# A change to a kernel

A Trainium2 kernel in Tile. Each change is traced through the code before it is run; then its result is given, and at the end why.

## The inputs

From the reference program:

~~~python
D_MODEL = 1024
BATCH = 1
SEQ = 256
DEPTH = 2
HEAD_DIM = 64
ROPE_THETA = 10000.0
RET_HEADS = 4
RET_DK = 64
RET_DV = 64
RET_CHUNK = 128
SWA_Q_HEADS = 6
SWA_KV_HEADS = 2
SWA_WINDOW = 128
SWA_BLOCK = 128
MLA_HEADS = 6
MLA_Q_RANK = 384
MLA_KV_RANK = 256
MLA_NOPE = 64
MLA_ROPE = 32
MLA_V = 64
MLA_BLOCK = 128
RET_W = RET_HEADS * RET_DV
SWA_W = SWA_Q_HEADS * HEAD_DIM
MLA_W = MLA_HEADS * MLA_V
D_MIX = RET_W + SWA_W + MLA_W
IN_SIZES = (
    RET_HEADS * RET_DK,
    RET_HEADS * RET_DK,
    RET_W,
    RET_W,
    SWA_Q_HEADS * HEAD_DIM,
    SWA_KV_HEADS * HEAD_DIM,
    SWA_KV_HEADS * HEAD_DIM,
    MLA_Q_RANK,
    MLA_KV_RANK,
    MLA_ROPE,
)
IN_COLS = sum(IN_SIZES)
N_EXPERTS = 16
N_GROUPS = 4
EXPERTS_PER_GROUP = N_EXPERTS // N_GROUPS
TOP_K = 2
D_EXPERT = 256
DEEPNORM_ALPHA = (2 * DEPTH) ** 0.25
DEEPNORM_BETA = (8 * DEPTH) ** -0.25
LN_EPS = 1e-5
RMS_EPS = 1e-6
NEG_INF = -1e30
DEPTH_2 = 1
N_ATTN_HEADS = 8
ATTN_WIDTH = N_ATTN_HEADS * HEAD_DIM
def setup_inputs(seed=0):
    out = dict(first_inputs(seed))
    for name, value in second_inputs(seed + 1).items():
        if name != "x":
            out[name + "_2"] = value
    return out
def setup_inputs(seed=0):
    import zlib
    import numpy as np
    out = dict(_drawn_inputs(seed))
    spreads = {}
    factors = {'ret_gn_w': 8.0,
     'swa_sinks': 8.0,
     'mla_q_norm_w': 5.343,
     'mla_kv_norm_w': 5.265,
     'norm1_g_2': 4.31,
     'conv_b_2': 6.33,
     'b_rg_2': 38.221,
     'b_ig_2': 32.626,
     'q_norm_g_2': 8.0,
     'k_norm_g_2': 8.0,
     'norm2_g_2': 9.439}
    for name, (base, spread) in spreads.items():
        noise = np.random.default_rng([zlib.crc32(name.encode()), seed]).standard_normal(out[name].shape)
        drawn = base * np.exp(spread * noise) if base else spread * noise
        out[name] = __import__('jax').numpy.asarray(drawn.astype(out[name].dtype))
    for name, factor in factors.items():
        out[name] = (out[name] * factor).astype(out[name].dtype)
    return out
~~~

## The kernel

This version passes the check below. Parts that the changes do not touch are left out, as marked.

~~~python
import math
from contextlib import ExitStack, nullcontext
import numpy as np
import concourse.bass as bass
import concourse.tile as tile
from concourse import mybir
from concourse._compat import with_exitstack
F32 = mybir.dt.float32
F32R = mybir.dt.float32r
BF = mybir.dt.bfloat16
I32 = mybir.dt.int32
AF = mybir.ActivationFunctionType
OP = mybir.AluOpType
AX = mybir.AxisListType
PSUM = bass.MemoryType.PSUM
P = 128
S = 256
D = 1024
KD = 8
DEPTH = 2
ALPHA = (2 * DEPTH) ** 0.25
LN_EPS = 1e-5
RMS_EPS = 1e-6
NEG = -1e30
CAP = 32
NE = 16
LIMIT = CAP
NU, NV, NH = 25, 17, 10
POOL_LO = {("wo", 2): (0, 2, 4, 6)}
HP = 100
DEEP = 2
ZB = "AB"
LOADS = 2
# ... lines 34 to 39 stand in the diff
def _constants():
    cols = []
    def put(name, a):
        a = np.asarray(a, np.float64).reshape(P, -1)
        CST[name] = (sum(c.shape[1] for c in cols), a.shape[1])
        cols.append(a)
    r = np.arange(P)
    put("ident", np.eye(P))
    pos = np.arange(S, dtype=np.float64)
    def ang(d):
        inv = 10000.0 ** (-np.arange(0, d, 2, dtype=np.float64) / d)
        return pos[:, None] * inv[None, :]
    a32 = ang(32)
    c32 = np.concatenate([np.cos(a32), np.cos(a32)], 1)
    s32 = np.concatenate([-np.sin(a32), np.sin(a32)], 1)
    ii, jj = r[:, None], r[None, :]
    put("cos32", c32.reshape(2, P, 32).transpose(1, 0, 2))
    put("sin32", s32.reshape(2, P, 32).transpose(1, 0, 2))
    put("cosT", np.tile(c32.T, (4, 1)))
    put("sinT", np.tile(s32.T, (4, 1)))
    a64 = ang(64).reshape(2, P, 32).transpose(1, 0, 2)
    put("cos64", np.cos(a64))
    put("sin64", np.sin(a64))
    lg = np.log(1.0 - 2.0 ** (-5.0 - np.arange(4, dtype=np.float64)))
    rel = np.arange(S)[None, :] - r[:, None]
# ... lines 65 to 71 stand in the diff
    r = np.arange(P)
    ii, jj = r[:, None], r[None, :]
    return np.concatenate([np.where(jj > ii, NEG, 0.0), np.where(jj <= ii, NEG, 0.0), np.where(ii >= jj, NEG, 0.0),
                           np.where(ii < jj, 1.0, 0.0)], 1).astype(np.float32)
_constants()
N_CST = sum(n for _, n in CST.values())
@with_exitstack
def tile_hybrid(ctx: ExitStack, tc: tile.TileContext, A, out, taps=None):
    nc = tc.nc
    PE, ACT, DVE, POOL = nc.tensor, nc.scalar, nc.vector, nc.gpsimd
# ... lines 82 to 84 left out
    sp = pool("sp", 1)
# ... lines 86 to 89 left out
    def st(shape, dt, tag, bufs=1):
        count[0] += 1
        name = f"{tag}_{count[0]}"
        if tag not in SIZES:
            return sp.tile(shape, dt, tag=tag, name=name, bufs=bufs)
        n, bufs = SIZES[tag]
        t = sp.tile([P, n], dt, tag=tag, name=name, bufs=bufs)
        dims = shape[1:]
        v = t[:, :math.prod(dims)]
        if len(dims) > 1:
            names = "abcd"[:len(dims)]
            v = v.rearrange(f"p ({' '.join(names)}) -> p {' '.join(names)}", **dict(zip(names, dims)))
        return v
    def bank(which):
        count[0] += 1
        p = psA if which == "A" else psB
        return p.tile([P, 512], F32, tag="ps" + which, name=f"ps{which}_{count[0]}")
    def dma(out_, in_):
        ins = nc.sync.dma_start(out=out_, in_=in_)
        if ORD:
            tc.keep_in_program_order(ins)
        return ins
    def late(ins):
        tc.keep_in_program_order(ins)
    def tap(name, aps):
# ... lines 115 to 121 stand in the diff
        k0 = 0
        for u, n in enumerate(ks):
            plan.append(((name, u), rows(ap, k0, n), n, ap.shape[-1]))
            k0 += n
    def plan_quad(l, q, part):
        es = range(4 * q, 4 * q + 4)
        for u in range(4 if part == "g" else 2):
            for e in es:
                if part == "g":
                    ap = rows(A["exp_w_gate_up"][l, e], 2 * u, 2)
                else:
                    ap = rows(A["exp_w_down"][l, e], 0, 2)[:, :, u * 512:u * 512 + 512]
                plan.append(((part, l, e, u), ap, 2, 512))
    for l in range(DEPTH):
        w = A["w_in"][l]
        planned(("c0", l), w[:, 0:512], (2,) * 4)
        planned(("c1", l), w[:, 512:832], (3, 3, 2))
        planned(("c4", l), w[:, 832:1344], (2,) * 4)
        planned(("uqn", l), A["mla_w_uq"][l][:, :384], (2, 1))
        planned(("uqr", l), A["mla_w_uq"][l][:, 384:], (2, 1))
        planned(("ukv", l), A["mla_w_ukv"][l], (1, 1))
        planned(("c2", l), w[:, 1344:1856], (2,) * 4)
        planned(("c3", l), w[:, 1856:2368], (2,) * 4)
        planned(("wo", l), A["w_out"][l], (1,) * 8)
        spare |= set(range(len(plan) + MOE_U, len(plan) + MOE_U + MOE_V))
        for q in range(5):
            if q < 4:
# ... lines 149 to 155 stand in the diff
        plan.append(((("wo", 2), u), rows(A["w_out_2"][0], ORDER2[u], 1), 1, D))
    for g in range(17):
        if g < 16:
            planned(("up", g), A["w_up_2"][0][:, g * 256:(g + 1) * 256], (4, 4))
        if g:
            planned(("dn", g - 1), A["w_down_2"][0][(g - 1) * 256:g * 256, :], (1, 1))
    loaded = []
    taken = [0]
    ahead = [10]
# ... lines 165 to 172 stand in the diff
            loaded.append(t)
    def take(name):
        assert plan[taken[0]][0] == name, (plan[taken[0]][0], name)
        t = loaded[taken[0]] if taken[0] < len(loaded) else None
        taken[0] += 1
        pump()
        if t is None:
            t = loaded[taken[0] - 1]
        loaded[taken[0] - 1] = None
        return t
    ready = {}
    def unit_hi(name):
        raw = take(name)
        _, a, b = raw.shape
        hi, lo = st([P, a, b], F32R, "u"), st([P, a, b], F32R, "u")
        ready[name] = raw, hi, lo
        return ACT.copy(hi, raw)
    def unit_lo(name, eng):
        raw, hi, lo = ready[name]
        eng.tensor_tensor(lo, raw, hi.bitcast(F32), op=OP.subtract)
    def unit(name):
        if name not in ready:
            unit_hi(name)
            unit_lo(name, POOL if name[0] in POOL_LO and name[1] in POOL_LO[name[0]] else DVE)
        _, hi, lo = ready.pop(name)
        return [(hi[:, j, :], lo[:, j, :]) for j in range(hi.shape[1])]
    def units(name, n, prep=None):
        for u in range(n):
            if prep:
                prep(u)
            for w in unit((name, u)):
                yield w
# ... lines 205 to 226 left out
    ident = cv("ident")
# ... lines 228 to 235 left out
    nones = cpool.tile([P, P], F32, tag="nones", name="nones")
# ... lines 237 to 246 left out
    def bcast_row(src, n, tag):
        t = st([P, n], F32, tag)
        dma(t, src.partition_broadcast(P))
        return t
# ... lines 251 to 260 left out
        POOL.tensor_scalar(rbias, rbias, 0.5, None, op0=OP.add)
# ... lines 262 to 264 left out
    def router_constants():
        ps = bank("B")
        for k in range(KD):
            PE.matmul(ps[:, :4 * NE], nones, rwg[:, k].rearrange("p n e -> p (n e)"), start=k == 0, stop=k == KD - 1)
        pv = ps[:, :4 * NE].rearrange("p (n e) -> p n e", n=4)
        ACT.activation(rwb, pv[:, 2:4], AF.Copy, scale=-1.0)
        DVE.scalar_tensor_tensor(rwg[:, :, 0:2], pv[:, None, 0:2].to_broadcast([P, KD, 2, NE]), 1.0 / D, rwg[:, :, 0:2],
                                 op0=OP.mult, op1=OP.add)
    def rpow(dst, src):
        n = src.shape[-1]
        POOL.tensor_tensor(dst, src, mhalf[:, :n], op=OP.pow)
    def split_out(dst_hi, dst_lo, src):
        ACT.copy(dst_hi, src)
        DVE.tensor_tensor(dst_lo, src, dst_hi.bitcast(F32), op=OP.subtract)
    def transposed(src, i, emit):
        for hf in range(2):
            ps = bank("B")
            for b in range(4):
                k = hf * 4 + b
                PE.transpose(ps[:, b * P:(b + 1) * P], src[:, k * P:(k + 1) * P], ident)
            emit(hf, i, ps.rearrange("p (b t) -> p b t", b=4))
    def new_T():
        t = [(st([P, 4, S], F32R, "v"), st([P, 4, S], F32R, "v")) for _ in range(2)]
        return t, [(t[k // 4][0][:, k % 4, :], t[k // 4][1][:, k % 4, :]) for k in range(KD)]
    def make_xT(src, i, t):
        def emit(hf, i, ps):
            d = (slice(None), slice(None), slice(i * P, (i + 1) * P))
            split_out(t[hf][0][d], t[hf][1][d], ps)
        transposed(src, i, emit)
    def mm3(ps, a, b, first, last, **kw):
        (ah, al), (bh, bl) = a, b
        PE.matmul(ps, ah, bh, start=first, stop=False, **kw)
        PE.matmul(ps, ah, bl, start=False, stop=False, **kw)
        PE.matmul(ps, al, bh, start=False, stop=last, **kw)
    def tk(x, i):
# ... lines 300 to 310 stand in the diff
        kw = dict(skip_group_check=True)
        for k, w in enumerate(units(name, nu)):
            for f in range(nf):
                mm3(res[f // 2][:, (f % 2) * S:(f % 2 + 1) * S], cl(w, f * P, f * P + P), xT[k],
                    k == 0 and f % 2 == 0, k == KD - 1 and f % 2 == 1, **kw)
        for f2, ps in enumerate(res):
            emit(f2, ps.rearrange("p (f t) -> p f t", f=2))
    def out_proj(mixT, name, order, held, region=None, hook=None):
        acc = [[bank("A") for _ in range(2)] for _ in range(2)]
        ws = []
        def go(i, n, w, hfs=(0, 1)):
            for hf in hfs:
                mm3(acc[i][hf], tk(mixT[order[n]], i), cl(w, hf * 512, hf * 512 + 512), n == 0, n == KD - 1)
        for n, w in enumerate(units(name, KD)):
            if n < KD - held:
                go(0, n, w)
                go(1, n, w)
            else:
                ws.append((n, w))
        if hook:
            pump(AHEAD_MOE)
        with region or nullcontext():
            for i in range(2):
                for hf in range(2):
                    for n, w in ws:
                        go(i, n, w, (hf,))
                    if hook:
                        hook(i, hf, acc)
        return acc
    HALF = [slice(0, 512), slice(512, 1024)]
    def residual(dst, resid, scale, acc, hf):
        c = HALF[hf]
        if scale == 1.0:
            DVE.tensor_tensor(dst[:, c], acc[hf], resid[:, c], op=OP.add)
        else:
            DVE.scalar_tensor_tensor(dst[:, c], resid[:, c], scale, acc[hf], op0=OP.mult, op1=OP.add)
    def ln_scale(bs):
        mv = st([P, 2], F32, "bn_m", 2)
        rs = st([P, 2], F32, "bn_r", 2)
        DVE.bn_aggr(mv, bs)
        POOL.tensor_scalar(rs[:, 0:1], mv[:, 1:2], LN_EPS, None, op0=OP.add)
        rpow(rs[:, 1:2], rs[:, 0:1])
        return mv[:, 0:1], rs[:, 1:2]
    def ln_stats(r):
        bs = st([P, 2, 6], F32, "bn_s", 2)
        for hf in range(2):
            DVE.bn_stats(bs[:, hf, :], r[:, HALF[hf]])
        return ln_scale(bs)
    def rms_scale(r):
        jk = st([P, 1024], F32, "v")
        ss = st([P, 3], F32, "rms_s", 2)
        ACT.activation(jk, r, AF.Square, accum_out=ss[:, 0:1])
        POOL.tensor_scalar(ss[:, 1:2], ss[:, 0:1], 1.0 / D, RMS_EPS, op0=OP.mult, op1=OP.add)
        rpow(ss[:, 2:3], ss[:, 1:2])
        return ss[:, 2:3]
    def rms_apply(r, scale, g):
        o = st([P, D], F32, "v")
        for c in HALF:
            DVE.scalar_tensor_tensor(o[:, c], r[:, c], scale, g[:, c], op0=OP.mult, op1=OP.mult)
        return o
    BLK = (slice(0, 128), slice(128, 384))
    def softmax_p(s, scale, sink):
# ... lines 373 to 382 left out
        for i in range(2):
            ACT.activation(p[:, BLK[i]], s[:, BLK[i]], AF.Exp, bias=nm[:, i:i + 1], scale=scale,
                           accum_out=sm[:, i:i + 1])
# ... lines 386 to 393 left out
    def transposed_p(p):
        ps = bank("B")
        pT = st([P, 384], F32, "h")
        for b in range(3):
            PE.transpose(ps[:, b * P:(b + 1) * P], p[:, b * P:(b + 1) * P], ident)
        ACT.copy(pT, ps[:, :384])
        return pT
    def weighted_v(pTs, vs, dst):
        ps = bank("B")
        for blk in range(2):
            for n in range(2):
                r = slice(64 * n, 64 * n + 64)
# ... lines 406 to 409 left out
        split_out(dst[0], dst[1], ps[:, :S])
    def run_heads(heads):
        ps, pTs = [], []
        for n in range(len(heads) + 1):
            if n < len(heads):
                ps.append(heads[n][0]())
            if n:
                pTs.append(transposed_p(ps[n - 1]))
                if n % 2 == 0:
                    weighted_v(pTs[-2:], [heads[n - 2][1], heads[n - 1][1]], heads[n - 1][2])
    def mix_layer(l, xT, prep=None):
        _, mix = new_T()
        prm = prms.pop()
        cqg, ckg, gnw = prm[:, 0:384], prm[:, 384:640], prm[:, 640:896]
        snk, nsnk = prm[:, 896:902], prm[:, 902:908]
        late(POOL.tensor_scalar(nsnk, snk, -1.0, None, op0=OP.mult))
        svm = st([P, 1024], F32, "v")
# ... lines 427 to 433 stand in the diff
            jk = st([P, 384], F32, "h")
            ACT.activation(jk, c0[i][:, :384], AF.Square, accum_out=ss[i][:, 0:1])
            POOL.tensor_scalar(ss[i][:, 2:3], ss[i][:, 0:1], 1.0 / 384, RMS_EPS, op0=OP.mult, op1=OP.add)
            rpow(ss[i][:, 4:5], ss[i][:, 2:3])
            ACT.copy(sv[:, i, :], c0[i][:, 384:512])
            DVE.scalar_tensor_tensor(cn[i][:, :384], c0[i][:, :384], ss[i][:, 4:5], cqg, op0=OP.mult, op1=OP.mult)
        c1 = tok_proj(xT, ("c1", l), 3, 320)
        for i in range(2):
            jk = st([P, 256], F32, "h")
            ACT.activation(jk, c1[i][:, :256], AF.Square, accum_out=ss[i][:, 1:2])
            POOL.tensor_scalar(ss[i][:, 3:4], ss[i][:, 1:2], 1.0 / 256, RMS_EPS, op0=OP.mult, op1=OP.add)
            rpow(ss[i][:, 5:6], ss[i][:, 3:4])
# ... lines 446 to 451 left out
            POOL.tensor_tensor(krt[:, i, 32:96].rearrange("p (a c) -> p a c", a=2),
                               kt[:, None, 0, :].to_broadcast([P, 2, 32]),
                               kt[:, None, 1, :].to_broadcast([P, 2, 32]), op=OP.add)
        cq = [st([P, 3, S], F32R, "v") for _ in range(2)]
        ck = [st([P, 2, S], F32R, "h") for _ in range(2)]
        for dst, d0, k0, n in ((cq, 0, 0, 2), (cq, 2, 2, 1), (ck, 0, 3, 2)):
            ps = bank("B")
            for k in range(n):
                for i in range(2):
                    PE.transpose(ps[:, k * S + i * P:k * S + (i + 1) * P], cn[i][:, (k0 + k) * P:(k0 + k + 1) * P], ident)
            split_out(dst[0][:, d0:d0 + n, :], dst[1][:, d0:d0 + n, :], ps[:, :n * S].rearrange("p (k t) -> p k t", k=n))
# ... lines 463 to 511 left out
        ps = bank("B")
# ... lines 513 to 608 left out
        DVE.reduce_sum(mu, ro8, axis=AX.X)
# ... lines 610 to 612 left out
        DVE.reduce_sum(va, o2, axis=AX.X)
# ... lines 614 to 617 left out
        DVE.tensor_tensor(ov, ov, rg, op=OP.mult)
# ... lines 619 to 625 left out
    def router(l, mix, X, gb):
        zT = [st([P, 4, S], F32, "v") for _ in range(2)]
        Z = [st([P, D], F32, "v") for _ in range(2)]
        bs = [st([P, 2, 6], F32, "bn_s", 2) for _ in range(2)]
        cnt = st([P, 4], F32, "ro_cn", 2)
        zhl, sel1, gat, stats = [], [], [], []
        T2 = range(2)
        def tl(tag, n=NE, dt=F32):
            return [st([P, n], dt, "ro_" + tag, 2) for _ in T2]
        lt, th, bi, sc, m8, rep, m8b = tl("lt"), tl("th"), tl("bi"), tl("sc"), tl("m8", 8), tl("rep", 8), tl("m8b", 8)
        eq, vr, sel, selB, ga, pos, gsum = (tl("eq", 4), tl("vr"), tl("sel"), tl("selB", dt=BF), tl("gat"), tl("pos"),
# ... lines 637 to 654 left out
        def normed(i):
            mean, rstd = stats[i]
# ... lines 657 to 693 left out
            DVE.tensor_tensor(sl, pos[i][:, :, None].to_broadcast(big), cv("slot")[:, None, :].to_broadcast(big),
                              op=OP.is_equal)
# ... lines 696 to 703 left out
        XG, X1 = [], []
# ... lines 705 to 712 left out
        def scaled(dst, k, ps, eng):
            g, b = lnT[:, 0, l, k:k + 1], lnT[:, 1, l, k:k + 1]
            if eng is DVE:
                DVE.tensor_scalar(dst, ps, g, b, op0=OP.mult, op1=OP.add)
            else:
                ACT.activation(dst, ps, AF.Identity, scale=g, bias=b)
        def second_half():
# ... lines 720 to 740 left out
        with tc.manual_schedule(engines={PE.engine, ACT.engine, DVE.engine, POOL.engine}):
# ... lines 742 to 750 left out
            pump(MOE_U + MOE_V)
            chosen(1)
            for i in T2:
                later = []
                for n in range(KD // 2):
                    ps = bank("AB"[n % 2])
                    for j in range(2):
                        gather(0, i, 2 * n + j, ps[:, j * SW:(j + 1) * SW])
                    for j in range(2):
                        later.append((XG[n][:, j, i, :], 2 * n + j, ps[:, j * SW:(j + 1) * SW]))
                    if i == 0:
                        if n < 3:
                            for a in later:
                                scaled(*a, ACT)
# ... lines 765 to 769 left out
                    else:
                        for a, eng in zip(later, (DVE, ACT)):
                            scaled(*a, eng)
                        later = []
                for a in later:
                    scaled(*a, DVE)
            sg = [st([P, NE, CAP], F32, "h") for _ in T2]
            for i in T2:
                POOL.tensor_tensor(sg[i], sel1[i].bitcast(F32), ga[i][:, :, None].to_broadcast([P, NE, CAP]), op=OP.mult)
            cint = st([P, 1], I32, "ro_ci")
# ... lines 780 to 786 stand in the diff
        for i in range(2):
            ps = bank("B")
            for q in range(4):
                PE.transpose(ps[:, q * P:(q + 1) * P], sg[i][:, 4 * q:4 * q + 4].rearrange("p e s -> p (e s)"), ident)
            pv = ps.rearrange("p (q t) -> p q t", q=4)
            DVE.reduce_sum(gsl[:, i], pv, axis=AX.X)
            DVE.tensor_scalar(back[:, i], pv, 0.0, None, op0=OP.not_equal)
        DVE.tensor_scalar(gsl, gsl, 0.5, None, op0=OP.mult)
        return gsl, back
    def swiglu(hp, gate, a):
        th = st([P, 256], F32, "h")
        ACT.activation(th, hp[:, 0:256], AF.Tanh, scale=0.5)
        DVE.scalar_tensor_tensor(th, th, 1.0, hp[:, 0:256], op0=OP.add, op1=OP.mult)
        DVE.scalar_tensor_tensor(a, hp[:, 256:512], gate, th, op0=OP.mult, op1=OP.mult)
    def transposed_a(a):
        ps = bank("B")
        aT = st([P, 2, P], F32, "h")
        for k in range(2):
# ... lines 805 to 811 stand in the diff
            for u in range(4):
                w = [take(("g", l, 4 * q + e, u)) for e in range(4)]
                for j in range(2):
                    k = 2 * u + j
                    for i in T2:
                        for e in range(4):
                            c = (4 * (q % 2) + e) * CAP
                            PE.matmul(hp[i][32 * e:32 * e + 32, :], XG[u][:, j, i, c:c + CAP], w[e][:, j, :],
                                      start=k == 0, stop=k == KD - 1)
            return hp
        def gated(q, hp):
            a = [st([P, 256], F32, "h") for _ in T2]
# ... lines 824 to 845 stand in the diff
        for q in range(4):
            if q == LOADS:
                loads()
            b = gated(q + 1, up(q + 1)) if q < 3 else None
# ... lines 850 to 872 stand in the diff
                    dma(wd[u], ed[:, u:u + 1, :])
                for i in range(2):
                    t = slice(i * P, (i + 1) * P)
                    hp = bank("B")
                    for k in range(KD):
                        PE.matmul(hp, xF[k // 4][:, k % 4, t], wg[k // 2][:, k % 2, :], start=k == 0, stop=k == KD - 1)
                    a = st([P, 256], F32, "h")
                    gh = st([P, 1], F32, "e_g", 2)
                    DVE.tensor_scalar(gh, gat[i][:, 0:1], 0.5, None, op0=OP.mult)
                    swiglu(hp, gh, a)
                    aT = transposed_a(a)
                    for c in HALF:
# ... lines 885 to 944 stand in the diff
        for n, nm in enumerate(("q_norm_g_2", "k_norm_g_2")):
            for b in range(2):
                late(dma(qg[64 * b:64 * b + 64, n:n + 1], A[nm].rearrange("o d -> d o")))
        late(POOL.memset(spl[:, 4], 1.0 / 19))
        POOL.tensor_scalar(qg[:, 0:1], qg[:, 0:1], 0.125, None, op0=OP.mult)
        lp = st([P, 4, 8], F32, "lrup")
        late(dma(lp, A["lru_p"]))
# ... lines 952 to 954 left out
        ACT.activation(spl[:, 2], spl[:, 1], AF.Exp, scale=-1.0)
        DVE.tensor_scalar(spl[:, 3], spl[:, 2], 2.0, None, op0=OP.add)
# ... lines 957 to 959 left out
        for c in (17, 15, 13, 11, 9, 7, 5, 3, 1):
            POOL.tensor_tensor(spl[:, 4], spl[:, 4], spl[:, 3], op=OP.mult)
            POOL.tensor_scalar(spl[:, 4], spl[:, 4], 1.0 / c, None, op0=OP.add)
# ... lines 963 to 965 left out
        POOL.tensor_tensor(spl[:, 4], spl[:, 4], spl[:, 0], op=OP.add)
# ... lines 967 to 970 left out
    tt, xT = new_T()
    def first_x(n):
        d = (slice(None), slice(2 * (n % 2), 2 * (n % 2) + 2), slice(None))
        split_out(tt[n // 2][0][d], tt[n // 2][1][d], xT0[n])
    for l in range(DEPTH):
        pump(AHEAD_MIX)
        mix = mix_layer(l, xT, first_x if l == 0 else None)
        if l == 0:
            X = [st([P, D], F32, "v") for _ in range(2)]
            for i in range(2):
# ... lines 981 to 1012 stand in the diff
            for k in range(2, -1, -1):
                d = 3 - k
                DVE.scalar_tensor_tensor(u[:, c, d:], u0[:, c, :S - d], lp[:, c, k:k + 1], u[:, c, d:],
                                         op0=OP.mult, op1=OP.add)
        gw = st([P, 8, P], F32, "v")
        POOL.memset(gw, 0.0)
        for n, nm in enumerate(("w_rg_2", "w_ig_2")):
            for b in range(2):
                dma(gw[64 * b:64 * b + 64, 4 * n:4 * n + 4, 64 * b:64 * b + 64],
                    A[nm][0].rearrange("(c b) i o -> b i c o", b=2)[b])
        gt = [st([P, 4, S], F32, "v") for _ in range(2)]
        def gate(n):
            for c2_ in range(2):
                ps = bank("B")
# ... lines 1027 to 1029 left out
                for f in range(2):
                    c = 2 * c2_ + f
                    ACT.activation(gt[n][:, c, :], ps[:, f * S:(f + 1) * S], AF.Tanh, bias=hb[:, c, n:n + 1], scale=0.5)
        qT = st([P, 4, S], F32, "v")
        kz = [st([P, 4, S], F32, "v") for _ in range(2)]
        POOL.memset(kz[0][64:128], 0.0)
        POOL.memset(kz[1][0:64], 0.0)
        def normed_heads(name):
            ps2 = tok_proj(hT, (name, 2), 4, 512)
            ns = []
            for i in range(2):
                sq = st([P, 512], F32, "h")
# ... lines 1042 to 1049 stand in the diff
                ns.append(qn)
            return ns
        def turned_heads(name, ns):
            for i in range(2):
                ps = bank("B")
                for b in range(4):
                    PE.transpose(ps[:, b * P:(b + 1) * P], ns[i][:, b * P:(b + 1) * P], ident)
                pb = ps.rearrange("p (b t) -> p b t", b=4)
                t = slice(i * P, (i + 1) * P)
                if name == "q":
                    ACT.activation(qT[:, :, t], pb, AF.Copy, scale=qg[:, 0:1])
                else:
                    for b in range(2):
                        r = slice(64 * b, 64 * b + 64)
# ... lines 1064 to 1067 left out
        for c in range(4):
            DVE.tensor_scalar(gt[0][:, c, :], gt[0][:, c, :], 1.0, spl[:, 5, c:c + 1], op0=OP.add, op1=OP.mult)
        mt, mix = new_T()
        aa, a2 = st([P, 4, S], F32, "v"), st([P, 4, S], F32, "v")
        ACT.activation(aa, gt[0], AF.Exp)
        ACT.activation(gt[0], gt[0], AF.Tanh, scale=-1.0)
        ACT.activation(a2, aa, AF.Square)
        DVE.scalar_tensor_tensor(a2, a2, 1.0, gt[0], op0=OP.add, op1=OP.mult)
        DVE.scalar_tensor_tensor(gt[1], gt[1], 1.0, u, op0=OP.add, op1=OP.mult)
        lru_act = ACT.activation(a2, a2, AF.Sqrt)
        DVE.scalar_tensor_tensor(gt[1], gt[1], 0.5, a2, op0=OP.mult, op1=OP.mult)
        for c in range(4):
            DVE.tensor_tensor_scan(u[:, c, :], aa[:, c, :], gt[1][:, c, :], 0.0, op0=OP.mult, op1=OP.add)
# ... lines 1081 to 1087 stand in the diff
                          mybir.DependencyReason.DATA), reason="its table is another")
        def gelu():
            ge = st([P, 4, S], F32, "v")
            ACT.activation(ge, gx, AF.Square)
            DVE.tensor_scalar(ge, ge, 0.044715, 1.0, op0=OP.mult, op1=OP.add)
            POOL.tensor_tensor(ge, ge, gx, op=OP.mult)
            DVE.tensor_scalar(ge, ge, -27.0, None, op0=OP.max)
            with tc.issue_after(both.ins):
                ACT.activation(ge, ge, AF.Exp, scale=-2.0 * math.sqrt(2.0 / math.pi))
            ACT.activation(ge, ge, AF.Ln, bias=1.0)
            ACT.activation(ge, ge, AF.Exp, scale=-1.0)
            POOL.tensor_tensor(ge, ge, gx, op=OP.mult)
            DVE.tensor_tensor(aa, ge, u, op=OP.mult)
            split_out(mt[1][0], mt[1][1], aa)
            tap("lru", [m[0].bitcast(F32) for m in mix[4:8]])
# ... lines 1103 to 1105 left out
        def head(h):
            f, kk = h // 2, kz[h % 2][:, h // 2, :]
            z = bank(ZB[h % len(ZB)])
# ... lines 1109 to 1114 left out
            with tc.issue_after(both.ins):
                ACT.activation(ab, ab, AF.Exp, scale=-1.0)
            ACT.activation(ab, ab, AF.Ln, bias=1.0)
            DVE.scalar_tensor_tensor(ab, z[:, :384], 0.0, ab, op0=OP.max, op1=OP.add)
            return z, ab
        def head_w(z, sps):
            PE.matmul(z[:, 0:S], cv("ntri"), sps[:, 0:S], start=False, stop=False, **kw)
            PE.matmul(z[:, P:S], nones, sps[:, S:384], start=False, stop=False, **kw)
# ... lines 1123 to 1126 left out
        zs, ws = [], []
        for n in range(8 + DEEP):
            if n < 8:
                with first():
                    zs.append(head(n))
            if n == GELU:
                gelu()
            h = n - DEEP
            if h >= 0:
                with first():
                    ws.append(head_w(*zs[h]))
                if h % 2:
                    weighted_v(ws[-2:], [lambda j, h=h_: v[:, j, h * 64:(h + 1) * 64] for h_ in (h - 1, h)],
# ... lines 1140 to 1146 stand in the diff
    X2 = []
    for i in range(2):
        X2.append(st([P, D], F32, "v"))
        for hf in range(2):
            residual(X2[i], X[i], 1.0, acc[i], hf)
        make_xT(rms_apply(X2[i], rms_scale(X2[i]), ng), i, tt)
    tap("x3", X2)
    pump(AHEAD_MLP)
    acc = [[bank("A") for _ in range(2)] for _ in range(2)]
    def mlp_up(g, ws):
        ps = bank("B")
        for k, w in enumerate(ws):
            for f in range(2):
                mm3(ps[:, f * S:(f + 1) * S], cl(w, f * P, f * P + P), hT[k], k == 0 and f == 0, k == KD - 1 and f == 1,
                    skip_group_check=True)
        return ps
    def mlp_act(ps):
# ... lines 1164 to 1167 left out
        DVE.tensor_tensor(rl, rl, rl, op=OP.mult)
        split_out(uh, ul, rl)
        return uh, ul
    def mlp_down(g, uT, ws):
        for i in range(2):
            for f in range(2):
                for hf in range(2):
                    mm3(acc[i][hf], tk((uT[0][:, f, :], uT[1][:, f, :]), i), cl(ws[f], hf * 512, hf * 512 + 512),
                        g == 0 and f == 0, g == 15 and f == 1)
    uw = list(units(("up", 0), 2))
    ps = mlp_up(0, uw)
# ... lines 1179 to 1191 left out
        for hf in range(2):
# ... lines 1193 to 1224 left out
def kernel(**inputs):
# ... lines 1226 to 1229 left out
    aps = {n[3:-5]: nc.dram_tensor(n, a.shape, mybir.dt.from_np(a.dtype), kind="ExternalInput").ap()
# ... lines 1231 to 1236 left out
~~~

## The check

Each version is built for the chip and then run in the instruction-level simulator with its race detector on. The run must end, and the outputs must be finite and agree with the reference within bounds. A version can fail by a data race, a semaphore race, a deadlock, NaN or inf, wrong values, a read of memory that it has not written, or a refusal by the build. The simulator fills memory that was never written with NaN and refuses most reads of bytes that still belong to an earlier tile. Tile gives a tile its slot at its first write; tiles of one tag take their slots in the order in which the code first writes them, while other ready work may be reordered; a deadlock over slots is found when the kernel is built. The race detector takes semaphore waits and drains, with what follows from them, as order. Queue order serves between TensorE's matmuls and transposes, except in the row-tile case below; on another engine it does not order a compute instruction's write after an earlier compute instruction's read, whatever the distance. It also counts as data races, when nothing orders them, two engines on one PSUM bank and 32-partition quadrant, reads included; two matmuls from different row tiles of one tiling mode into one bank and quadrant; and two Pool instructions in which different Q7 cores both read or both write the same 16 partitions, the cores being counted from each operand's start partition. A wait on an engine's compute instruction covers its earlier compute instructions. Most reads of SBUF or PSUM bytes last written under another tensor's name are refused, padding included.

## Change 1, to the kernel above

~~~diff
--- before.py
+++ after.py
@@ -34,6 +34,7 @@
 GELU = 1
 MOE_U, MOE_V = 25, 7
 ORD = 0
+BY_TILE = True
 ORDER2 = (4, 5, 6, 7, 0, 1, 2, 3)
 AHEAD_MIX, AHEAD_MOE, AHEAD_IF, AHEAD_MLP = 12, 24, 14, 7
 CST = {}
@@ -65,7 +66,7 @@
     dec = np.stack([np.where(rel >= 0, np.exp(np.maximum(rel, 0) * g), 0.0) * 0.125 for g in lg], 1)
     put("decay", dec)
     put("ntri", np.where(ii >= jj, -1.0, 0.0))
-    put("slot", np.tile(np.arange(CAP) - 10000.0, (P, 1)))
+    put("slot", np.tile(np.where(np.arange(CAP) < LIMIT, np.arange(CAP) - 10000.0, 1.0), (P, 1)))
     return np.concatenate(cols, 1).astype(np.float32)
 MASKS = ("m_causal", "m_prev", "m_stick", "before")
 def _masks():
@@ -115,7 +116,7 @@
         if taps and name in taps:
             for n, a in enumerate(aps):
                 dma(taps[name][:, n, :], a)
-    plan, fences, spare = [], [], set()
+    plan, spare = [], set()
     def rows(ap, k0, n):
         return ap[k0 * P:(k0 + n) * P, :].rearrange("(j p) c -> p j c", p=P)
     def planned(name, ap, ks):
@@ -149,7 +150,6 @@
                 plan_quad(l, q, "g")
             if q:
                 plan_quad(l, q - 1, "d")
-        fences.append(len(plan))
     for n, c in (("vv", 1024), ("xl", 1536), ("k", 512), ("q", 0), ("gl", 2048)):
         planned((n, 2), A["w_in_2"][0][:, c:c + 512], (2,) * 4)
     for u in range(8):
@@ -165,8 +165,7 @@
     def pump(n=None):
         if n is not None:
             ahead[0] = n
-        stop = fences[0] + AHEAD_IF if fences else len(plan)
-        while len(loaded) < min(len(plan), stop, taken[0] + ahead[0]):
+        while len(loaded) < min(len(plan), taken[0] + ahead[0]):
             _, ap, a, b = plan[len(loaded)]
             t = st([P, a, b], F32, "v" if len(loaded) in spare else "u")
             dma(t, ap)
@@ -300,11 +299,18 @@
         return x[0][:, i * P:(i + 1) * P], x[1][:, i * P:(i + 1) * P]
     def cl(w, a, b):
         return w[0][:, a:b], w[1][:, a:b]
-    def tok_proj(xT, name, nu, n, prep=None):
+    def tok_proj(xT, name, nu, n, prep=None, by_tile=False):
         res = [bank("A") for _ in range(2)]
-        for k, w in enumerate(units(name, nu, prep)):
+        ws = units(name, nu, prep)
+        if by_tile:
+            ws = list(ws)
             for i in range(2):
-                mm3(res[i][:, :n], tk(xT[k], i), w, k == 0, k == KD - 1)
+                for k, w in enumerate(ws):
+                    mm3(res[i][:, :n], tk(xT[k], i), w, k == 0, k == KD - 1)
+        else:
+            for k, w in enumerate(ws):
+                for i in range(2):
+                    mm3(res[i][:, :n], tk(xT[k], i), w, k == 0, k == KD - 1)
         return res
     def chan_proj(xT, name, nu, nf, emit):
         res = [bank("A") for _ in range(nf // 2)]
@@ -427,7 +433,7 @@
         sv = svm[:, :256].rearrange("p (i c) -> p i c", i=2)
         mv = svm[:, 256:].rearrange("p (i c) -> p i c", i=2)
         with (tc.manual_schedule(engines={ACT.engine, DVE.engine}) if prep else nullcontext()):
-            c0 = tok_proj(xT, ("c0", l), 4, 512, prep)
+            c0 = tok_proj(xT, ("c0", l), 4, 512, prep, BY_TILE and l > 0)
         cn = [st([P, 640], F32, "v") for _ in range(2)]
         ss = [st([P, 6], F32, "ml_s", 2) for _ in range(2)]
         for i in range(2):
@@ -780,7 +786,7 @@
             DVE.tensor_tensor(cnt[:, 2:3], cnt[:, 0:1], cnt[:, 1:2], op=OP.max)
             DVE.tensor_copy(cint, cnt[:, 2:3])
         most = nc.values_load(cint[0:1, 0:1], min_val=0, max_val=S)
-        return X1, XG, second_half, sg, ga, most
+        return X1, XG, second_half, sg, (ga, pos, most)
     def way_back(sg):
         gsl = st([P, 2, 4], F32, "ro_gsl")
         back = st([P, 2, 4, P], F32R, "v")
@@ -805,7 +811,7 @@
             PE.transpose(ps[:, k * P:(k + 1) * P], a[:, k * P:(k + 1) * P], ident)
         ACT.copy(aT, ps[:, :256].rearrange("p (k s) -> p k s", k=2))
         return aT
-    def experts(l, XG, second_half, sg, loads):
+    def experts(l, X1, XG, second_half, sg, route, loads, gb2):
         T2 = range(2)
         def up(q):
             hp = [bank("B") for _ in T2]
@@ -824,22 +830,37 @@
             for i in T2:
                 swiglu(hp[i], gsl[:, i, q:q + 1], a[i])
             return a
+        def product(w, aT):
+            yp = bank("B")
+            for k in range(2):
+                for e in range(4):
+                    PE.matmul(yp[32 * e:32 * e + 32, :], aT[:, k, 32 * e:32 * e + 32], w[e][:, k, :], start=k == 0, stop=k == 1)
+            y = [st([P, 512], F32R, "h") for _ in T2]
+            split_out(y[0], y[1], yp)
+            return y
+        def returned(q, i, hf, y):
+            for n in T2:
+                PE.matmul(acc[i][hf], back[:, i, q, :], y[n], start=q == 0 and n == 0, stop=q == 3 and n == 1)
         def down(q, a):
             aT = [transposed_a(a[i]) for i in T2]
-            for hf in range(2):
+            for hf in T2:
                 w = [take(("d", l, 4 * q + e, hf)) for e in range(4)]
-                ys = []
+                ys = [product(w, aT[i]) for i in T2]
                 for i in T2:
-                    yp = bank("B")
-                    for k in range(2):
-                        for e in range(4):
-                            PE.matmul(yp[32 * e:32 * e + 32, :], aT[i][:, k, 32 * e:32 * e + 32], w[e][:, k, :],
-                                      start=k == 0, stop=k == 1)
-                    ys.append([st([P, 512], F32R, "h") for _ in range(2)])
-                    split_out(ys[i][0], ys[i][1], yp)
-                for i in T2:
-                    for n in range(2):
-                        PE.matmul(acc[i][hf], back[:, i, q, :], ys[i][n], start=q == 0 and n == 0, stop=q == 3 and n == 1)
+                    returned(q, i, hf, ys[i])
+        def last(w, a, begin, middle):
+            aT = [transposed_a(a[i]) for i in T2]
+            order = [(i, hf) for i in T2 for hf in T2]
+            ys = []
+            for n in range(6):
+                if n < 4:
+                    ys.append(product(w[order[n][1]], aT[order[n][0]]))
+                if n > 1:
+                    i, hf = order[n - 2]
+                    returned(3, i, hf, ys[n - 2])
+                    begin(i, hf)
+                    if hf:
+                        middle(i)
         hp = up(0)
         gsl, back = way_back(sg)
         a = gated(0, hp)
@@ -850,23 +871,31 @@
             if q == 0:
                 second_half()
                 acc = [[bank("A") for _ in range(2)] for _ in range(2)]
-            down(q, a)
-            a = b
-        return acc
-    def moe_dense(l, acc, X, gat, most):
+            if q == 2:
+                moe_dense(l, X1, *route)
+                pump(AHEAD_IF)
+            if q < 3:
+                down(q, a)
+                a = b
+        w = [[take(("d", l, 12 + e, hf)) for e in range(4)] for hf in T2]
+        norm = second_norm(l, X1, acc, gb2)
+        with tc.manual_schedule(engines={ACT.engine, DVE.engine, POOL.engine}):
+            next(norm)
+            last(w, a, *next(norm))
+            return next(norm)
+    def moe_dense(l, X, gat, pos, most):
         with tc.If(most > LIMIT):
             xF = [st([P, 4, S], F32, "v") for _ in range(2)]
-            R = [st([P, D], F32, "v") for _ in range(2)]
             def emit(hf, i, ps):
                 ACT.copy(xF[hf][:, :, i * P:(i + 1) * P], ps)
             for i in range(2):
                 transposed(X[i], i, emit)
-                DVE.memset(R[i], 0.0)
+                DVE.scalar_tensor_tensor(gat[i], pos[i], LIMIT - 10000.0, gat[i], op0=OP.is_ge, op1=OP.mult)
             with tc.For_i(0, NE, 1) as e:
                 eg = A["exp_w_gate_up"][l, bass.ds(e, 1)].rearrange("o (j p) c -> p (o j) c", p=P)
                 ed = A["exp_w_down"][l, bass.ds(e, 1)].rearrange("o (j p) c -> p (o j) c", p=P)
-                wg = [st([P, 2, 512], F32, "u") for u in range(4)]
-                wd = [st([P, 1, D], F32, "u") for u in range(2)]
+                wg = [st([P, 2, 512], F32, "v") for u in range(4)]
+                wd = [st([P, 1, D], F32, "v") for u in range(2)]
                 for u in range(4):
                     dma(wg[u], eg[:, 2 * u:2 * u + 2, :])
                 for u in range(2):
@@ -885,60 +914,62 @@
                         yp = bank("B")
                         for k in range(2):
                             PE.matmul(yp, aT[:, k, :], wd[k][:, 0, c], start=k == 0, stop=k == 1)
-                        DVE.tensor_tensor(R[i][:, c], R[i][:, c], yp, op=OP.add)
+                        DVE.scalar_tensor_tensor(X[i][:, c], yp, 1.0 / ALPHA, X[i][:, c], op0=OP.mult, op1=OP.add)
                     nx = st([P, NE], F32, "ro_nx", 2)
                     DVE.tensor_copy(nx[:, 0:NE - 1], gat[i][:, 1:NE])
                     DVE.tensor_copy(nx[:, NE - 1:NE], gat[i][:, 0:1])
                     DVE.tensor_copy(gat[i], nx)
-            for i in range(2):
-                for hf in range(2):
-                    DVE.tensor_copy(acc[i][hf], R[i][:, HALF[hf]])
-    def second_norm(X1, acc, gb, ng, nxt):
+    def second_norm(l, X1, acc, gb):
+        nxt = ("c0", l + 1) if l < DEPTH - 1 else ("vv", 2)
+        final = l == DEPTH - 1
         tt, xT = new_T()
         r = [st([P, D], F32, "v") for _ in range(2)]
-        X, N, stats = [], [], []
+        o = [st([P, D], F32, "v") for _ in range(2)]
+        bs = [st([P, 2, 6], F32, "bn_s", 2) for _ in range(2)]
+        stats = [None, None]
+        g, b = gb[3:5] if final else gb[0:2]
         late(unit_hi((nxt, 0)))
+        unit_lo((nxt, 0), POOL)
         unit_hi((nxt, 1))
-        def begin(i):
-            for hf in range(2):
-                residual(r[i], X1[i], ALPHA, acc[i], hf)
-            stats.append(ln_stats(r[i]))
+        unit_lo((nxt, 1), POOL)
+        yield
+        def begin(i, hf):
+            residual(r[i], X1[i], ALPHA, acc[i], hf)
+            DVE.bn_stats(bs[i][:, hf, :], r[i][:, HALF[hf]])
         def middle(i):
-            X.append(st([P, D], F32, "v"))
-            for c in HALF:
-                DVE.scalar_tensor_tensor(X[i][:, c], r[i][:, c], stats[i][0], gb[0][:, c], op0=OP.subtract, op1=OP.mult)
-        def end(i):
-            for c in HALF:
-                DVE.scalar_tensor_tensor(X[i][:, c], X[i][:, c], stats[i][1], gb[1][:, c], op0=OP.mult, op1=OP.add)
-        begin(0)
-        middle(0)
-        unit_lo((nxt, 1), POOL)
-        end(0)
-        if ng is None:
-            unit_lo((nxt, 0), DVE)
-            make_xT(X[0], 0, tt)
-            begin(1)
-            middle(1)
-            unit_hi((nxt, 2))
-            unit_lo((nxt, 2), DVE)
-            end(1)
-            make_xT(X[1], 1, tt)
-            unit_hi((nxt, 3))
-            unit_lo((nxt, 3), DVE)
-        else:
-            scale = rms_scale(X[0])
-            unit_lo((nxt, 0), DVE)
-            begin(1)
-            make_xT(rms_apply(X[0], scale, ng), 0, tt)
-            middle(1)
-            unit_hi((nxt, 2))
-            end(1)
-            scale = rms_scale(X[1])
-            unit_lo((nxt, 2), DVE)
-            make_xT(rms_apply(X[1], scale, ng), 1, tt)
-            unit_hi((nxt, 3))
-            unit_lo((nxt, 3), DVE)
-        return X, xT
+            stats[i] = ln_scale(bs[i])
+            if i == 0:
+                unit_hi((nxt, 2))
+                unit_lo((nxt, 2), POOL)
+            for hf, c in enumerate(HALF):
+                DVE.scalar_tensor_tensor(o[i][:, c], r[i][:, c], stats[i][0], g[:, c], op0=OP.subtract, op1=OP.mult)
+                DVE.scalar_tensor_tensor(o[i][:, c], o[i][:, c], stats[i][1], b[:, c], op0=OP.mult, op1=OP.add)
+                ps = bank("B")
+                for n in range(4):
+                    k = hf * 4 + n
+                    PE.transpose(ps[:, n * P:(n + 1) * P], o[i][:, k * P:(k + 1) * P], ident)
+                d = (slice(None), slice(None), slice(i * P, (i + 1) * P))
+                split_out(tt[hf][0][d], tt[hf][1][d], ps.rearrange("p (b t) -> p b t", b=4))
+            if i == 0:
+                unit_hi((nxt, 3))
+                unit_lo((nxt, 3), DVE)
+        yield begin, middle
+        if not final:
+            yield o, xT, None
+        sc = []
+        for i in range(2):
+            mean, rstd = stats[i]
+            t = st([P, 4], F32, "rms_s", 2)
+            sc.append(t)
+            POOL.tensor_scalar(t[:, 3:4], mean, -1.0, rstd, op0=OP.mult, op1=OP.mult)
+            ACT.activation(r[i], r[i], AF.Identity, scale=rstd, bias=t[:, 3:4])
+            for n, op in enumerate((OP.mult, OP.add)):
+                POOL.tensor_tensor(r[i], r[i], gb[n], op=op)
+            ACT.activation(o[i], r[i], AF.Square, accum_out=t[:, 0:1])
+            POOL.tensor_scalar(t[:, 1:2], t[:, 0:1], 1.0 / D, RMS_EPS, op0=OP.mult, op1=OP.add)
+            rpow(t[:, 2:3], t[:, 1:2])
+            POOL.tensor_scalar(t[:, 3:4], t[:, 2:3], t[:, 2:3], 1.0 / 64, op0=OP.mult, op1=OP.mult)
+        yield r, xT, sc
     def second_params():
         qg = st([P, 2], F32, "qkg")
         spl = st([P, 6, 4], F32, "spl")
@@ -981,32 +1012,40 @@
                 dma(X[i], A["x"][i * P:(i + 1) * P, :])
             router_constants()
         gb = [bcast_row(A[n][l], D, "v") for n in ("ln1_g", "ln1_b")]
-        X, XG, second_half, sg, gat, most = router(l, mix, X, gb)
+        X, XG, second_half, sg, route = router(l, mix, X, gb)
         if l == DEPTH - 1:
             params = second_params()
         gb2 = []
         def loads():
             gb2[:] = [bcast_row(A[n][l], D, "v") for n in ("ln2_g", "ln2_b")]
-            if l == DEPTH - 1:
-                gb2.append(bcast_row(A["norm1_g_2"][0], D, "v"))
-            else:
+            if l < DEPTH - 1:
                 load_prm(l + 1)
-        acc = experts(l, XG, second_half, sg, loads)
-        tap(f"x1_{l}", X)
-        pump(AHEAD_MIX)
-        moe_dense(l, acc, X, gat, most)
-        fences.pop(0)
-        with tc.manual_schedule(engines={ACT.engine, DVE.engine, POOL.engine}):
-            X, xT = second_norm(X, acc, gb2[:2], gb2[2] if l == DEPTH - 1 else None, ("c0", l + 1) if l < DEPTH - 1 else ("vv", 2))
+                return
+            ng = bcast_row(A["norm1_g_2"][0], D, "v")
+            gb2.append(ng)
+            for n in range(2):
+                gb2.append(st([P, D], F32, "v"))
+                POOL.tensor_tensor(gb2[-1], gb2[n], ng, op=OP.mult)
+        X, xT, scale = experts(l, X, XG, second_half, sg, route, loads, gb2)
         tap(f"x2_{l}", X)
-    def mix_second(hT, params):
+    def mix_second(hT, params, scale):
         qg, spl, lp, hb = params
-        vp = tok_proj(hT, ("vv", 2), 4, 512)
+        vp = tok_proj(hT, ("vv", 2), 4, 512, None, BY_TILE)
         v = st([P, 2, 512], F32, "v")
+        srow = st([P, S], F32, "h")
+        ps = bank("B")
         for i in range(2):
-            ACT.copy(v[:, i, :], vp[i])
+            ACT.activation(v[:, i, :], vp[i], AF.Copy, scale=scale[i][:, 2:3])
+            dg = st([P, P], F32, "h")
+            POOL.tensor_scalar(dg, ident, scale[i][:, 2:3], -1.0, op0=OP.mult, op1=OP.mult)
+            PE.matmul(ps[:, i * P:(i + 1) * P], nones, dg, start=True, stop=True)
+        ACT.copy(srow, ps[:, :S])
+        def scaled(dst):
+            def emit(f2, ps):
+                DVE.tensor_tensor(dst[:, 2 * f2:2 * f2 + 2, :], ps, srow[:, None, :].to_broadcast([P, 2, S]), op=OP.mult)
+            return emit
         u0 = st([P, 4, S], F32, "v")
-        chan_proj(hT, ("xl", 2), 4, 4, lambda f2, ps: ACT.copy(u0[:, 2 * f2:2 * f2 + 2, :], ps))
+        chan_proj(hT, ("xl", 2), 4, 4, scaled(u0))
         u = st([P, 4, S], F32, "v")
         for c in range(4):
             DVE.tensor_scalar(u[:, c, :], u0[:, c, :], lp[:, c, 3:4], lp[:, c, 4:5], op0=OP.mult, op1=OP.add)
@@ -1042,8 +1081,9 @@
                 s8 = st([P, 3, 8], F32, "s_s8", 2)
                 ACT.activation(sq, ps2[i], AF.Square)
                 DVE.reduce_sum(s8[:, 0], sq.rearrange("p (h e) -> p h e", h=8), axis=AX.X)
-                POOL.tensor_scalar(s8[:, 1], s8[:, 0], 1.0 / 64, RMS_EPS, op0=OP.mult, op1=OP.add)
+                POOL.tensor_scalar(s8[:, 1], s8[:, 0], scale[i][:, 3:4], RMS_EPS, op0=OP.mult, op1=OP.add)
                 rpow(s8[:, 2], s8[:, 1])
+                POOL.tensor_scalar(s8[:, 2], s8[:, 2], scale[i][:, 2:3], None, op0=OP.mult)
                 qn = st([P, 512], F32, "h")
                 DVE.tensor_tensor(qn.rearrange("p (h e) -> p h e", h=8), ps2[i].rearrange("p (h e) -> p h e", h=8),
                                   s8[:, 2, :, None].to_broadcast([P, 8, 64]), op=OP.mult)
@@ -1081,7 +1121,7 @@
         qn = normed_heads("q")
         turned_heads("k", kn)
         gx = st([P, 4, S], F32, "v")
-        chan_proj(hT, ("gl", 2), 4, 4, lambda f2, ps: ACT.copy(gx[:, 2 * f2:2 * f2 + 2, :], ps))
+        chan_proj(hT, ("gl", 2), 4, 4, scaled(gx))
         turned_heads("q", qn)
         both = ACT.preload_act_table_set("natural_log_exp_and_others")
         tc.add_manual_dep(both.ins, lru_act.ins.name, mybir.DependencyInfo(mybir.DependencyClass.NoSync,
@@ -1140,7 +1180,7 @@
                                mix[h // 2])
         tap("attn", [m[0].bitcast(F32) for m in mix[0:4]])
         return mix
-    mix = mix_second(xT, params)
+    mix = mix_second(xT, params, scale)
     ng = bcast_row(A["norm2_g_2"][0], D, "v")
     acc = out_proj(mix, ("wo", 2), ORDER2, 4)
     tt, hT = new_T()
~~~

### Trace

1. The diff, hunk by hunk.
- `BY_TILE = True` is a new constant. The `slot` constant gets a `LIMIT` mask.
- `fences` goes, and with it the `stop` bound in `pump`. This touches the "u" and "v" weight loads.
- `tok_proj` gains a `by_tile` order that holds all its units first. It uses two A banks and up to 16 "u" tiles of hi and lo.
- `router` returns `(ga, pos, most)`.
- `experts` gets `product`, `returned` and `last`. `moe_dense` and `pump(AHEAD_IF)` move to q == 2. The quad 3 "d" weights are all taken before `second_norm` starts.
- `moe_dense` masks `gat` by `pos`, adds into X, and takes `wg` and `wd` from "v".
- `second_norm` becomes a generator. `o` and `r` are "v" tiles, the units are "u" tiles, and the last layer yields scales.
- `mix_second` folds the RMS scale in through `srow`, `dg` and `s8`. `gb2` gains two products.

2. `slot`. With `LIMIT = CAP = 32`, every `np.arange(CAP) < LIMIT` is true, so the table equals the old one. This closes at once.

3. `moe_dense` arithmetic. Does the overflow path count a token twice? `gat = (pos >= LIMIT - 10000) * gat` keeps only the assignments whose rank has no slot. The loop adds `yp * (1.0 / ALPHA)` to X, and `residual` later forms `ALPHA * X + acc`, so each overflow term enters once. `xF` is made from X before the loop changes X. The lines that write `pos` are left out. Its use against `slot` shows the offset of -10000 for chosen tokens, and `gat` should be zero elsewhere. `scalar_tensor_tensor` reads SBUF tiles and one PSUM tile (`yp`), and one PSUM input is legal for VectorE.

4. PSUM during the If at q == 2. Four A banks hold `acc`, with quads 0 and 1 accumulated. Does a matmul inside the If clear their bits? The Trainium skill's page "PSUM — Partial Sum Buffer" says that a first matmul clears bits over its own 2 KiB bank and the quadrants it writes. The dense matmuls go to `bank("B")`, which is another pool. The accumulation in `acc` stays intact.

5. "v" at the If in the last layer. Live are X1 (2), `gb2` (2 + 2 = 4, since `ng` is last read in `loads`) and `back` (1). XG is free after `up(3)`. That makes 7. Inside come `xF` (2), `wg` (4) and `wd` (2), so 15 of NV = 17. It fits.

6. Weight window. Count plan entries from the start of a layer's expert weights. Each "g" quad has 16 tiles and each "d" quad has 8, so the order g0 g1 d0 g2 d1 g3 d2 d3 takes 96 entries. Entries 25 to 31 are in `spare` and use "v"; all others use "u". At q == 2, after `up(3)`, `taken` is 64 + 16 = 80. `pump(MOE_U + MOE_V)` set `ahead` to 32. With `stop` gone, `loaded` may reach 112, which asks for 32 untaken "u" tiles against NU = 25. Whether `second_half` (lines left out) lowers `ahead` cannot be seen, so the next step uses only the smallest window that the printed lines allow.

7. After the If, `pump(AHEAD_IF)` sets `ahead` to 14. No later printed line changes it before `second_norm`. `down(2)` takes 8 tiles and frees them. Then `w = [[take(("d", l, 12 + e, hf)) ...]]` takes entries 88 to 95, so `taken` is 96 and 8 "u" tiles are live. They are read only in `product`, called from `last`.

8. Run `next(norm)` to its first yield, with `loaded` at the minimum.
- `unit_hi((nxt, 0))`: `take` makes `taken` 97 and `pump` brings `loaded` to at least 97 + 14 = 111. Raw entries 96 to 110 are 15 tiles. With d3 that is 8 + 15 = 23. `hi` and `lo` of unit 0 make 25, so all slots are used.
- `unit_lo((nxt, 0), POOL)` reads raw 96 for the last time and frees one slot, leaving 24.
- `unit_hi((nxt, 1))`: `taken` is 98, and `pump` loads entry 111 into the freed slot, which makes 25 again. Next, `ACT.copy(hi, raw)` is the first write of `hi` of unit 1. It needs slot 26.

9. Can any of the 25 be freed before that copy? The eight d3 tiles wait for `product`. The fifteen raws 97 to 111 are not done: raw 97 is the source of this very copy and is read again by `unit_lo`, and the rest belong to units taken later. `hi` and `lo` of unit 0 are kept in `ready` for the next projection. Only d3 is independent of the new units.

10. Can d3 run first by reordering? The block is `with tc.manual_schedule(engines={ACT.engine, DVE.engine, POOL.engine})`. `next(norm)` is written before `last(w, a, ...)`. `product` needs `aT`, and `transposed_a` fills it with `ACT.copy(aT, ...)`. On ScalarE that copy stands behind `ACT.copy(hi, raw)` of unit 1. So the unit 1 copy waits for a "u" slot held by d3, d3 waits for `product`, `product` waits for `aT`, and `aT` waits behind the unit 1 copy. The cycle is closed. A larger `loaded`, as in step 6, only makes it worse, with the cycle reached already at unit 0.

11. Is the slot count certain? The definition of `SIZES` is left out, but `NU, NV, NH = 25, 17, 10` are the buffer counts for "u", "v" and "h", and `MOE_U = 25` agrees. Before the change the fence let 14 raws pass, and all "d" tiles were finished before `unit_hi`, so 14 raws plus a few splits fitted in 25. The added 8 held tiles are what overflows.

12. Remaining places, briefly. In `last`, trips n = 0 and 1 make products only, trips 2 and 3 make and return one each, and trips 4 and 5 only return. `middle(i)` runs after hf = 1, when both `bn_stats` halves are written. In `mix_second`, `dg` is -scale on the diagonal. `nones` is all -1 if its name is right (its fill is left out), so the product is +scale along the row. The q and k scale uses `t[:, 3:4] = scale² / 64`, which matches the mean square of scaled heads. `o[i]` as a junk output for Square is written after its transposes read it, and Tile tracks that.

13. Weighing. The arithmetic closes. The slot cycle on "u" occurs in layer 0, follows from printed counts under manual order, and is met while the kernel is built, before any run. The forecast is a deadlock over the "u" slots at the first write of unit 1's `hi` or earlier, because `pump` without the fence loads the next layer's weights while d3 is still held.

Verdict before the run: it deadlocks (chance of passing: 13 in 100).

### Result

The version deadlocked.

~~~text
DeadlockException: Deadlock detected!
Tile u_609_2611 (needed by I-2613, InstTensorTensor from kernel.py::191) is waiting for a slot of tag 'u' of pool 'sp' (bufs=25); all of that tag's slots are held by u_507_2219, u_508_2221, u_509_2223, u_510_2225, u_517_2257, u_518_2259, u_519_2261, u_520_2263, u_532_2303, u_533_2305, u_534_2307, u_535_2309, u_536_2327, u_537_2329, u_538_2331, u_539_2333, u_540_2351, u_541_2353, u_542_2355, u_543_2357, u_544_2375, u_545_2377, u_546_2379, u_547_2381, u_608_2610.
If the tiles on a line above must be live at the same time, raise bufs= for their tag or give some of them another tag.
  line 1273, in kernel: with tile.TileContext(nc) as tc:
~~~

## Trying a fix

Steps 6 and 10 found it: ahead stayed 32, so u_507 to u_510, u_517 to u_520 are quad 3's "d" weights and u_532 to u_547 raws 96 to 111; with hi u_608 they fill bufs=25, and lo u_609 waits. The window must narrow before up(3).

~~~diff
--- before.py
+++ after.py
@@ -37,5 +37,5 @@
 BY_TILE = True
 ORDER2 = (4, 5, 6, 7, 0, 1, 2, 3)
-AHEAD_MIX, AHEAD_MOE, AHEAD_IF, AHEAD_MLP = 12, 24, 14, 7
+AHEAD_MIX, AHEAD_MOE, AHEAD_IF, AHEAD_MLP = 12, 24, 10, 7
 CST = {}
 def _constants():
@@ -867,4 +867,5 @@
         for q in range(4):
             if q == LOADS:
+                pump(AHEAD_IF)
                 loads()
             b = gated(q + 1, up(q + 1)) if q < 3 else None
@@ -874,5 +875,4 @@
             if q == 2:
                 moe_dense(l, X1, *route)
-                pump(AHEAD_IF)
             if q < 3:
                 down(q, a)
~~~

At the loop head of q == 2, loaded is 96 and stays there through up(3). At unit 1, taken is 98 and loaded 108: 11 raws, 8 held weights and 4 splits make 23 of 25. Units 2 and 3 come after the last product, so 8 slots are free again. The last layer counts alike. The remaining risk is a fault the deadlock hid: 15 of 17 "v" slots, likely counts in left-out lines, or the new scale path. Chance of passing: 66 in 100.

The patched version passed the check.

The run confirms that the narrower window builds and passes in the simulator (the patched version was not run on a chip). The patch cures the fault; the moved `pump` and the 10 were not tested apart. It gives up prefetch depth from `up(3)` on. "The window must narrow before up(3)" is too strong: narrowing at `taken` 72, inside `up(3)`, leaves `loaded` at 104 and also fits by the count.

## Why change 1 failed

Tile keeps the first writes of one tag in program order, and `tc.manual_schedule` keeps ScalarE's copies in the written order, so a tile held for a later product has to fit beside every tile of its tag that is still live at the first writes placed before that product. Before the change two things protected these lines: `stop` in `pump` capped `loaded` at 110, and every down tile was finished before `unit_hi`.

On a chip. The build stops while the instructions are being ordered, so no program exists and nothing reaches a chip.

The trace in hindsight. The forecast was right and so was its cause; steps 6 to 10 decided it. Step 6's 112 is the real load count. Step 8 took the smallest window, with `loaded` at 111, and so stopped at unit 1's `hi`; the build stopped at unit 0's `lo`, the unit that step 10 allowed for with a larger `loaded`.

Step 1 miscounts in "up to 16 "u" tiles of hi and lo": four units with two tiles each make 8. It also says that `pump(AHEAD_IF)` moves; the call is new, since the lines before the change have `pump(AHEAD_MIX)` ahead of the If and use `AHEAD_IF` only in `stop`. Step 11's last sentence names only half of the cause: with `loaded` still capped at 110, unit 1 would count 13 raws, 8 held tiles and 4 splits, which is 25 and fits, so the lost cap is needed for the overflow too.

Open doubts settled: the message prints the count for "u" that step 11 inferred, and its holders match a window still at 32 after `second_half`, whose lines are left out. The pass of the patched version also bears on steps 3 and 12: the outputs agree with the reference within the bounds, on the paths that the check's inputs take. Whether those inputs enter the If of `moe_dense` is not shown.

To carry over. When a change widens a prefetch, or holds tiles for a use that a manually ordered block puts after other first writes of their tag, count the held tiles, the prefetched tiles and the new split tiles that are live at once against the tag's slots. Take the highest `loaded` reached so far for the prefetched tiles, since lowering `ahead` unloads nothing.
